# Transformer block: gated recurrence, attention, and product-key expert layer

A Trainium2 kernel in Tile, and a series of changes to it. Each change is traced through the code, then its result is given.

The kernel processes 512 tokens as four tiles of 128, with one `Front` object for tile 0 in plain float32 and a second for tiles 1 to 3 that splits each operand of its weight products into two float32r halves. Each `Front` streams its weights through the `w` tiles (the first loads alternate units into `wh` and `wl` instead), runs the recurrence, the attention and the gates, and in `post` leaves normalised activations and routing queries. Tiles 0 and 3 take their expert `u` rows by GpSimd gathers that a `Pump` called `rows` spreads over the weight loads and the blocks of `hidden`, while tiles 1 and 2 compute all expert columns densely in `hidden`. Tiles 1, 2 and 0 apply the `v` rows densely through gate matrices that `scatter_steps` builds from `pk` and `pk3`, and tile 3 gathers its `v` rows. Tile inserts every semaphore wait from the traced order of reads and writes and from manual dependencies, and a tag's slot passes on when all accesses of the earlier tile are done.

## The inputs

The reference program's inputs, by name, type and shape:

~~~text
x: float32 [1, 512, 1024]
norm1_g: float32 [1, 1024]
w_in: float32 [1, 1024, 6400]
hg_norm_g: float32 [1, 128]
hg_lb_logits: float32 [2, 512]
q_norm_g: float32 [1, 64]
k_norm_g: float32 [1, 64]
w_branch_a: float32 [1, 512, 1024]
w_branch_b: float32 [1, 256, 1024]
w_out: float32 [1, 1024, 1024]
norm2_g: float32 [1, 1024]
peer_wq: float32 [1, 1024, 1024]
peer_subkeys: float32 [1, 8, 2, 128, 64]
peer_u: float32 [1, 16384, 1024]
peer_v: float32 [1, 16384, 1024]
~~~

## The kernel

This version passes the check below. Parts that the changes do not touch are left out, as marked.

~~~python
from contextlib import ExitStack
import concourse.bass as bass
import concourse.tile as tile
from concourse import mybir
from concourse.masks import make_identity
from concourse._compat import with_exitstack
F32 = mybir.dt.float32
F32R = mybir.dt.float32r
BF16 = mybir.dt.bfloat16
I32 = mybir.dt.int32
U32 = mybir.dt.uint32
AF = mybir.ActivationFunctionType
ALU = mybir.AluOpType
AX = mybir.AxisListType
PSUM = bass.MemoryType.PSUM
P = 128
S = 512
D = 1024
KC = D // P
NM = 384
HG_HEADS = 4
CH = 64
NR, RQ = 4, 32
NKEY = 128
PH = 8
TOPK = 16
EPS = 1e-6
BIG = 3.0e38
NEG = -1.0e30
RND = 12582912.0
RUNS = [TOPK // (a + 1) for a in range(TOPK)]
NCAND = sum(RUNS)
UG = (0, 3)
UD = (1, 2)
VD = (1, 2, 0)
NU = len(UD) * P
GT = 16
NGT = len(VD) * P // GT
GB = 8
LPOOL = 5
ROWS_F = 2.6
NPRE, RING = 72, 56
LDVE = 3
ROUTE1, ROUTE2, SCAT_H = 12, 30, 2
GS, EGB = 4, 2
ACT3 = {0: (0, 4, 8, 12), 1: (0, 4, 8, 12), 2: (0, 4, 8)}
ROWS_H, ROWS_D = 0.6, 1.9
UK, WBUFS, WSBUFS, ATB = 4, 2, 4, 2
C_G1, C_HGN, C_LB, C_QG, C_KG, C_END = 0, 8, 9, 17, 18, 19
M_ATT, M_HG, M_END = 0, 512, 640
W_IN, W_AB, W_OUT, W_Q, W_END = 0, 25, 29, 33, 37
@with_exitstack
def kernel_body(ctx: ExitStack, tc: tile.TileContext, x, wst, par, cst, cols, g2, keys, u, v, ut, vr, out):
    nc = tc.nc
    const = ctx.enter_context(tc.tile_pool(name="const", bufs=1, side="left"))
    ident = const.tile([P, P], F32, name="ident")
    make_identity(nc, ident)
    eps = const.tile([P, 2], F32, name="eps")
    nc.vector.memset(eps[:, 0:1], EPS)
    nc.vector.memset(eps[:, 1:2], 64 * EPS)
    root = const.tile([P, 1], F32, name="root")
# ... lines 62 to 64 left out
    wp = fctx.enter_context(tc.tile_pool(name="wp", bufs=WBUFS, side="right"))
    wsp = fctx.enter_context(tc.tile_pool(name="wsp", bufs=WSBUFS, side="right"))
    hp = fctx.enter_context(tc.tile_pool(name="hp", bufs=1, side="right"))
    fp = fctx.enter_context(tc.tile_pool(name="fp", bufs=1, side="right"))
    sp = fctx.enter_context(tc.tile_pool(name="sp", bufs=2, side="right"))
    ps = fctx.enter_context(tc.tile_pool(name="ps", bufs=3, space=PSUM, side="right"))
    psb = fctx.enter_context(tc.tile_pool(name="psb", bufs=3, space=PSUM, side="right"))
    pvg = ctx.enter_context(tc.tile_pool(name="pvg", bufs=1, space=PSUM, side="left"))
    def halves(hi, lo, x, eng=None):
        nc.scalar.activation(hi, x, AF.Copy)
        (eng or nc.vector).tensor_tensor(out=lo, in0=x, in1=hi.bitcast(F32), op=ALU.subtract)
        return hi, lo
    def accumulate(out, ws, xs, cut, w_stays, k0=0, last=KC - 1):
        for k, w in enumerate(ws, k0):
            if isinstance(w, tuple):
                x = xs[0][:, k], xs[1][:, k]
                ops = [(w[0], x[0]), (w[0], x[1]), (w[1], x[0])]
            else:
                ops = [(w, xs[:, k])]
            for i, (w, x) in enumerate(ops):
                l, r = (w[:, cut], x) if w_stays else (x[:, cut], w)
                nc.tensor.matmul(out, l, r, start=(k == 0 and i == 0), stop=(k == last and i == len(ops) - 1))
    par_sb = fp.tile([P, C_END], F32, name="par_sb")
    nc.scalar.dma_start(out=par_sb, in_=par)
    cst_sb = fp.tile([P, M_END], BF16, name="cst_sb")
    nc.scalar.dma_start(out=cst_sb, in_=cst)
    hsel = fp.tile([P, 2], F32, name="hsel")
# ... lines 92 to 94 left out
    reset = fp.tile([P, NM], F32, name="reset")
    nc.vector.memset(reset, 1.0)
    nc.vector.memset(reset.rearrange("p (c s) -> p c s", s=CH)[:, :, 0:1], 0.0)
    lbt = fp.tile([P, 6, HG_HEADS], F32, name="lbt")
    lg = par_sb[:, C_LB:C_LB + 8].rearrange("p (r h) -> p r h", r=2)
    lb, oml = lbt[:, 4], lbt[:, 5]
    kT = fp.tile([P, 6, S], F32, name="kT")
    va = fp.tile([P, S // P, 4, 64], F32, name="va")
    vres = fp.tile([P, 2, 4, 4, 64], F32, name="vres")
    states = [sp.tile([P, HG_HEADS, P], F32, name="state", bufs=3)]
    nc.vector.memset(states[0], 0.0)
    def by_residue(tokens):
        return tokens.rearrange("p c (q r) -> p c r q", r=NR)
    def rstd_of(dst, ss, n):
        nc.scalar.activation(dst, ss, AF.Sqrt, bias=eps[:, 0:1], scale=1.0 / n)
        nc.vector.reciprocal(dst, dst)
    class Front:
        def __init__(self, tiles, split, after_unit):
            self.tiles, self.split, self.after_unit = tiles, split, after_unit
            n = self.n = len(tiles)
            N = self.N = n * P
            self.t0 = tiles[0] * P
            self.units = 0
            hT = hp.tile([P, KC, NM], F32R if split else F32, name="hT")[:, :, :N]
            lT = hp.tile([P, KC, NM], F32R, name="xl")[:, :, :N] if split else None
            g1 = par_sb[:, C_G1:C_G1 + KC]
            xs = hp.tile([P, NM // P, D], F32, name="pairB")
            for t in range(n):
                xn = xs[:, t]
                nc.sync.dma_start(out=xn, in_=x[self.t0 + t * P:self.t0 + (t + 1) * P])
                r = self.rstd(xn)
                self.last_norm = nc.vector.tensor_scalar(xn, xn, r, None, op0=ALU.mult)
                tk = slice(t * P, (t + 1) * P)
                for c in range(0, KC, 4):
                    pt = ps.tile([P, 4, P], F32, name="pt")
                    for k in range(4):
                        nc.tensor.transpose(pt[:, k], xn[:, (c + k) * P:(c + k + 1) * P], ident)
                    gain = g1[:, c:c + 4, None].to_broadcast([P, 4, P])
                    if split:
                        xg = sp.tile([P, 4, P], F32, name="pT")
                        nc.vector.tensor_mul(xg, pt, gain)
                        halves(hT[:, c:c + 4, tk], lT[:, c:c + 4, tk], xg)
                    else:
                        nc.vector.tensor_mul(hT[:, c:c + 4, tk], pt, gain)
            self.hT = (hT, lT) if split else hT
        def rstd(self, xt):
            scr = sp.tile([P, D], BF16, name="s2")
            st = sp.tile([P, 2], F32, name="st")
            nc.scalar.activation(scr, xt, AF.Square, accum_out=st[:, 0:1])
            rstd_of(st[:, 1:2], st[:, 0:1], D)
            return st[:, 1:2]
        def slot(self, i, ks):
            src = lambda k, n: wst[i][:, k * 256:(k + n) * 256].rearrange("p (k c) -> p k c", k=n)
            for k0 in range(ks.start, ks.stop, UK):
                n = min(UK, ks.stop - k0)
                if not self.split and k0 % (2 * UK):
                    for j in range(0, n, 2):
                        w = wsp.tile([P, 2, 256], F32, name="wl" if j else "wh")
                        nc.sync.dma_start(out=w, in_=src(k0 + j, 2))
                        yield k0 + j - ks.start, [w[:, k] for k in range(2)]
                    continue
                w = wp.tile([P, UK, 256], F32, name="w")
                self.after_unit(nc.sync.dma_start(out=w[:, :n], in_=src(k0, n)))
                if not self.split:
                    yield k0 - ks.start, [w[:, k] for k in range(n)]
                    continue
                for j in range(0, n, 2):
                    h = halves(wsp.tile([P, 2, 256], F32R, name="wh"), wsp.tile([P, 2, 256], F32R, name="wl"), w[:, j:j + 2],
                               nc.gpsimd if self.units % LPOOL == 0 and ks.stop - ks.start == KC and i < W_OUT else nc.vector)
                    self.units += 1
                    yield k0 + j - ks.start, [tuple(a[:, k] for a in h) for k in range(2)]
        def products(self, i, ks, x, outs, w_stays):
            last = ks.stop - ks.start - 1
            units = []
            for k0, ws in self.slot(i, ks):
                units.append((k0, ws))
                for out, cut, alone in outs:
                    if alone:
                        accumulate(out, ws, x, cut, w_stays, k0, last)
            for out, cut, alone in outs:
                for k0, ws in units if not alone else ():
                    accumulate(out, ws, x, cut, w_stays, k0, last)
        def proj_T(self, i, x=None, ks=slice(0, KC)):
            outs = [psb.tile([P, 512], F32, name="pp")[:, :self.N] for _ in range(2)]
            self.products(i, ks, self.hT if x is None else x, [(pt, slice(j * P, (j + 1) * P), True) for j, pt in enumerate(outs)], True)
            return enumerate(outs)
        def proj_N(self, i, x=None):
            outs, parts = [], []
            for t0 in range(0, self.n, 2):
                m = min(2, self.n - t0)
                pt = psb.tile([P, 2, 256], F32, name="pp")[:, :m]
                parts += [(pt[:, t], slice((t0 + t) * P, (t0 + t + 1) * P), t == 0) for t in range(m)]
                outs.append((slice(t0, t0 + m), pt))
            self.products(i, slice(0, KC), self.hT if x is None else x, parts, False)
            return outs
        def proj_hgrn(self):
            N, n = self.N, self.n
            pa = hp.tile([P, 2, HG_HEADS, NM], F32, name="pairA")[:, :, :, :N]
            pb = hp.tile([P, 2, HG_HEADS, NM], F32, name="pairB")[:, :, :, :N]
            sq, kk, lf, G2 = pa[:, 0], pa[:, 1], pb[:, 0], pb[:, 1]
            vs = hp.tile([P, 2, NM // P, 512], F32, name="vs")
# ... lines 196 to 209 left out
            G = chunks(G2)
            for hd in range(HG_HEADS):
                nc.vector.tensor_tensor_scan(G2[:, hd], reset[:, :N], lf[:, hd], 0.0, op0=ALU.mult, op1=ALU.add)
            eG = const.tile([P, KC * NU], F32, name="hH")[:, :HG_HEADS * N].rearrange("p (h n) -> p h n", n=N)
            self.dec = sp.tile([P, HG_HEADS, NM // CH], F32, name="dec")
# ... lines 215 to 231 left out
            ya = lambda n: const.tile([P, KC * NU], F32R if self.split else F32, name=n)[:, :HG_HEADS * N].rearrange(
                "p (h n) -> p h n", n=N)
            self.yaT = (ya("hH"), ya("hL")) if self.split else ya("hH")
        def hgrn(self, t):
# ... lines 236 to 238 left out
            pt = ps.tile([P, HG_HEADS, P], F32, name="pt")
            for hd in range(HG_HEADS):
                nc.tensor.transpose(pt[:, hd], ksT[:, hd, tk], ident)
            ks = sp.tile([P, HG_HEADS, P], F32, name="ks", bufs=1)
            nc.scalar.activation(ks, pt, AF.Copy)
            pa = ps.tile([P, HG_HEADS, P], F32, name="pt")
            for hd in range(HG_HEADS):
                nc.tensor.matmul(pa[:, hd], ki[:, hd, tk], qd[:, hd, tk], start=True, stop=True)
            at = sp.tile([P, HG_HEADS, P], F32, name="at", bufs=ATB)
# ... lines 248 to 250 left out
            for c in range(P // CH):
# ... lines 252 to 254 left out
                pu = ps.tile([P, HG_HEADS, P], F32, name="pt")
                for hd in range(HG_HEADS):
                    nc.tensor.matmul(pu[:, hd], ks[cs, hd], vt[cs, t, hd * P:(hd + 1) * P], start=True, stop=True)
                new = sp.tile([P, HG_HEADS, P], F32, name="state", bufs=3)
# ... lines 259 to 263 left out
            po = ps.tile([P, HG_HEADS, P], F32, name="pt")
# ... lines 265 to 269 left out
            ss = sp.tile([P, 2, HG_HEADS], F32, name="ss")
            scr = sp.tile([P, P], BF16, name="scr2", bufs=1)
# ... lines 272 to 274 left out
            ya = sp.tile([P, HG_HEADS, P], F32, name="ks", bufs=1)
# ... lines 276 to 278 left out
            py = ps.tile([P, HG_HEADS, P], F32, name="pt")
# ... lines 280 to 288 left out
        def proj_attn(self):
# ... lines 290 to 292 left out
            for b in range(3):
                vt = None if b == 0 else sp.tile([P, NM // P, 4, 64], F32, name="s2")
# ... lines 295 to 300 left out
            for b in range(3):
                s2 = sp.tile([P, NM // P, 4, 64], F32, name="s2")
                rk = sp.tile([P, 2, NM // P, 4], F32, name="rk")
                kn = sp.tile([P, NM // P, 4, 64], F32, name="s2")
# ... lines 305 to 311 left out
                for j in range(2):
                    pk2 = ps.tile([P, NM // P, P], F32, name="pt")
# ... lines 314 to 317 left out
            qy = hp.tile([P, KC, NM], F32, name="vs")[:, :, :N]
            self.qT, self.ybT = qy[:, :6].rearrange("p c (t r q) -> p c t r q", r=NR, q=RQ), qy[:, 6:]
            if self.split:
                self.ybT = [hp.tile([P, 2, NM], F32R, name=f"yb{i}")[:, :, :N] for i in range(2)]
            self.rq = sp.tile([P, NM // P, 12], F32, name="rqn", bufs=1)[:, :n]
            pq = pvg.tile([P, 512], F32, name="vg")
            pq = pq[:, :n * 12].rearrange("p (t n) -> p t n", t=n)
            for b in range(3):
                s2 = sp.tile([P, 2, NM // P, NR, RQ], F32, name="s2")
# ... lines 327 to 336 left out
        def attn(self, t):
            T = self.tiles[t]
            tk = slice(t * P, (t + 1) * P)
            yb = sp.tile([P, 4, 64], F32, name="yb", bufs=1)
            po = pvg.tile([P, 512], F32, name="vg")[:, :256].rearrange("p (n e) -> p n e", e=64)
# ... lines 342 to 344 left out
            for hh in range(4):
                pt = ps.tile([P, 512], F32, name="pt")
                sc = sp.tile([P, 512], F32, name="at", bufs=ATB)
                m3 = sp.tile([P, 2], F32, name="m3")
# ... lines 349 to 370 left out
                pt = ps.tile([P, 4, P], F32, name="pt")
                pT = sp.tile([P, 4, P], F32, name="pT")
# ... lines 373 to 377 left out
                if n0 == 2 and w1 == P:
                    nc.scalar.activation(pT, pt, AF.Copy)
                else:
                    nc.scalar.activation(pT[:, :n0], pt[:, :n0], AF.Copy)
                    nc.scalar.activation(pT[:w1, 2:], pt[:w1, 2:], AF.Copy)
                for i in range(n0):
                    nc.tensor.matmul(po[:, hh], pT[:, i], va[:, j0 + i, hh], start=(i == 0), stop=False)
                for g in (1, 2):
                    for r in range(NR):
                        rs = slice(r * RQ, (r + 1) * RQ)
                        nc.tensor.matmul(po[rs, hh], pT[:w1, 1 + g, rs], vres[:w1, g - 1, r, hh], start=False,
                                         stop=(g == 2), tile_position=(0, r * RQ))
                nc.vector.tensor_scalar(yb[:, hh], po[:, hh], m3[:, 1:2], None, op0=ALU.mult)
            pt = ps.tile([P, 4, P], F32, name="pt")
            ybf = yb.rearrange("p n e -> p (n e)")
            for i in range(2):
                nc.tensor.transpose(pt[:, i], ybf[:, i * P:(i + 1) * P], ident)
            pt = pt[:, :2].rearrange("p c (r q) -> p c r q", q=RQ)
            if self.split:
                halves(*(by_residue(y[:, :, tk]) for y in self.ybT), pt)
            else:
                nc.scalar.activation(by_residue(self.ybT[:, :, tk]), pt, AF.Copy)
        def proj_gates(self):
            self.ga = hp.tile([P, KC, NM], F32, name="pairA")[:, :, :self.N]
            self.gb = hp.tile([P, KC, NM], F32, name="pairB")[:, :, :self.N]
            for i, dst in enumerate((self.ga, self.gb)):
                for b in range(4):
                    for j, pt in self.proj_T(W_IN + 17 + 4 * i + b):
                        nc.scalar.activation(dst[:, 2 * b + j], pt, AF.Copy)
            with tc.issue_after(self.last_exp.ins):
                for dst in (self.ga, self.gb):
                    for b in range(4):
                        nc.scalar.activation(dst[:, 2 * b:2 * b + 2], dst[:, 2 * b:2 * b + 2], AF.Sigmoid)
        def post(self):
            ga, gb, N, n = self.ga, self.gb, self.N, self.n
            mT = ga
            if self.split:
                mT = [hp.tile([P, KC, NM], F32R, name=m)[:, :, :N] for m in ("hT", "xl")]
            for g, ks, y in ((ga, slice(0, 4), self.yaT), (gb, slice(4, 6), self.ybT)):
                for b in range(4):
                    c = slice(2 * b, 2 * b + 2)
                    for j, pt in self.proj_T(W_AB + b, y, ks):
                        nc.vector.tensor_mul(g[:, 2 * b + j], pt, g[:, 2 * b + j])
                    if g is gb:
                        (nc.vector if self.split else nc.gpsimd).tensor_tensor(out=ga[:, c], in0=ga[:, c], in1=gb[:, c], op=ALU.add)
                        if self.split:
                            halves(mT[0][:, c], mT[1][:, c], ga[:, c])
            g2b = fp.tile([P, 6 * S], F32, name="kT") if self.split else const.tile([P, KC * NU], F32, name="hL")
            g2b = g2b[:, :D]
            nc.sync.dma_start(out=g2b, in_=bass.AP(tensor=g2.tensor, offset=g2.offset, ap=[[0, P], [1, D]]))
            xt = hp.tile([P, NM // P, D], F32, name="pairB")[:, :n]
            ss = sp.tile([P, NM // P, 5], F32, name="ssx", bufs=1)[:, :n]
            scr = sp.tile([P, 256], BF16, name="scrx", bufs=1)
            nc.sync.dma_start(out=xt, in_=x[self.t0:self.t0 + N].rearrange("(t p) d -> p t d", p=P))
            for b in range(4):
                for ts, pt in self.proj_N(W_OUT + b, mT):
                    xs = xt[:, ts, b * 256:(b + 1) * 256]
                    nc.vector.tensor_add(xs, pt, xs)
                    for t in range(ts.start, ts.stop):
                        nc.scalar.activation(scr, xt[:, t, b * 256:(b + 1) * 256], AF.Square, accum_out=ss[:, t, b:b + 1])
                if b == 2:
                    nc.scalar.activation(root, ss[:, 0, b:b + 1], AF.Sqrt)
            nc.vector.tensor_reduce(out=ss[:, :, 4], in_=ss[:, :, :4], axis=AX.X, op=ALU.add)
            rstd_of(ss[:, :, 4], ss[:, :, 4], D)
            h2T = hp.tile([P, KC, NM], F32R if self.split else F32, name="vs")[:, :, :N]
            if self.split:
                h2T = h2T, hp.tile([P, KC, NM], F32R, name="xl")[:, :, :N]
                hu = self.hu = [const.tile([P, KC * NU], F32R, name=m).rearrange("p (k n) -> p k n", k=KC) for m in ("hH", "hL")]
            h2s = hp.tile([P, NM // P, D], F32, name="pairA")
            for t, T in enumerate(self.tiles):
                h2 = h2s[:, t]
                if T in UG:
                    h2 = h2g[T] = const.tile([P, D], F32, name="h2g")
                self.last_h2 = nc.vector.scalar_tensor_tensor(h2, xt[:, t], ss[:, t, 4:5], g2b, op0=ALU.mult, op1=ALU.mult)
                for c in range(0, KC, 4):
                    pt = ps.tile([P, 4, P], F32, name="pt")
                    for k in range(4):
                        nc.tensor.transpose(pt[:, k], h2[:, (c + k) * P:(c + k + 1) * P], ident)
                    tk = slice(t * P, (t + 1) * P)
                    if self.split:
                        halves(*(h[:, c:c + 4, tk] for h in h2T), pt)
                    else:
                        nc.scalar.activation(h2T[:, c:c + 4, tk], pt, AF.Copy)
                    if T in UD:
                        d0 = UD.index(T) * P
                        halves(*(h[:, c:c + 4, d0:d0 + P] for h in hu), pt)
                nc.sync.dma_start(out=out[T * P:(T + 1) * P], in_=xt[:, t])
            rqs = [rq_pool.tile([P, PH, P], F32, name="rq") for _ in range(n)]
            for b in range(4):
                for j, pt in self.proj_T(W_Q + b, h2T):
                    for t in range(n):
                        nc.scalar.activation(rqs[t][:, 2 * b + j], pt[:, t * P:(t + 1) * P], AF.Copy)
            return rqs
    def top16(vals, ids, src):
        w = src.shape[-1]
        rest = rt.tile([P, NKEY], F32, name="rest")
        nc.vector.max(out=vals[:, 0:8], in_=src)
        nc.vector.max_index(out=ids[:, 0:8], in_max=vals[:, 0:8], in_values=src)
        nc.vector.match_replace(out=rest[:, :w], in_to_replace=vals[:, 0:8], in_values=src, imm_value=-BIG)
        nc.vector.max(out=vals[:, 8:16], in_=rest[:, :w])
        nc.vector.max_index(out=ids[:, 8:16], in_max=vals[:, 8:16], in_values=rest[:, :w])
    bank = [0]
    def route_bank(T):
        bank[0] += 1
        pt = pvg.tile([P, 512], F32, name="vg") if T and bank[0] % 2 else pr.tile([P, 512], F32, name="pr")
        return pt.rearrange("p (n k) -> p n k", k=NKEY)
    def thirds(i, x):
        w, dst = pk3[:, i], pk[:, i, 2:]
        nc.vector.tensor_copy(dst[:, 0], x)
        nc.vector.tensor_tensor(out=w, in0=x, in1=dst[:, 0], op=ALU.subtract)
        nc.vector.tensor_copy(dst[:, 1], w)
        nc.vector.tensor_tensor(out=w, in0=w, in1=dst[:, 1], op=ALU.subtract)
        nc.vector.tensor_copy(dst[:, 2], w)
    def routing(T, rq):
        gate = gates[:, T]
        full = rt.tile([P, P], F32, name="full")
        sv = rt.tile([P, PH, TOPK], F32, name="sv")
        for b in range(0, PH, 4):
            tv = rt.tile([P, 4, 2, TOPK], F32, name="tv")
            ti = rt.tile([P, 4, 2, TOPK], U32, name="ti")
            for f in range(2):
# ... lines 499 to 502 left out
                ssb = rt.tile([P, 4, NKEY], F32, name="ssb")
# ... lines 504 to 506 left out
            tf = rt.tile([P, 4, 2, TOPK], F32, name="tf")
            nc.vector.tensor_copy(tf, ti)
            nc.vector.tensor_scalar(tf[:, :, 0], tf[:, :, 0], float(NKEY), None, op0=ALU.mult)
            cs = rt.tile([P, 4, NCAND], F32, name="cs")
            ci = rt.tile([P, 4, NCAND], F32, name="ci")
# ... lines 512 to 525 left out
            si = rt.tile([P, 4, TOPK], U32, name="si")
            sf = rt.tile([P, 4, TOPK], BF16, name="sf")
            idf = rt.tile([P, 4, TOPK], F32, name="idf")
# ... lines 529 to 533 left out
            for n in range(4):
                eq = rt.tile(shp, BF16, name="eq")
                sel = rt.tile(shp, F32, name="sel", bufs=2)
# ... lines 537 to 542 left out
                if T in UG:
                    hn = slice((b + n) * TOPK, (b + n + 1) * TOPK)
                    nc.vector.tensor_copy(idx[:, UG.index(T), hn], idf[:, n])
            hs = slice(b * TOPK, (b + 4) * TOPK)
            idff = idf.rearrange("p h k -> p (h k)")
            nc.vector.tensor_copy(full[:, hs], idff)
        gt = gate.rearrange("p (h k) -> p h k", k=TOPK)
        gs = rt.tile([P, 2, PH], F32, name="gs")
        nc.vector.tensor_tensor(out=gt, in0=sv, in1=sv[:, :, 0:1].to_broadcast([P, PH, TOPK]), op=ALU.subtract)
        nc.scalar.activation(gt, gt, AF.Exp)
        nc.vector.tensor_reduce(out=gs[:, 0], in_=gt, axis=AX.X, op=ALU.add)
        nc.vector.reciprocal(gs[:, 1], gs[:, 0])
        nc.vector.tensor_tensor(out=gt, in0=gt, in1=gs[:, 1, :, None].to_broadcast([P, PH, TOPK]), op=ALU.mult)
        if T in VD:
            pt = route_bank(T)
            i12 = rt.tile([P, 4, NKEY], F32, name="ssb")
            nc.vector.tensor_scalar(i12[:, 0], full, 1.0 / NKEY, -63.5 / NKEY, op0=ALU.mult, op1=ALU.add)
            nc.vector.tensor_scalar(i12[:, 0], i12[:, 0], RND, RND, op0=ALU.add, op1=ALU.subtract)
            nc.vector.scalar_tensor_tensor(i12[:, 1], i12[:, 0], -float(NKEY), full, op0=ALU.mult, op1=ALU.add)
            for j in range(2):
                nc.tensor.transpose(pt[:, 1 + j], i12[:, j], ident)
            nc.vector.tensor_copy(pk[:, VD.index(T), 0:2], pt[:, 1:3])
            if T in UD:
                nc.tensor.transpose(pt[:, 3], gate, ident)
                thirds(VD.index(T), pt[:, 3])
    nrow, behind = [0], []
    def row(index, src):
        pool, name = row_places[nrow[0] % len(row_places)]
        nrow[0] += 1
        r = pool.tile([P, D], F32, name=name)
        d = nc.gpsimd.indirect_dma_start(out=r, out_offset=None, in_=src,
                                         in_offset=bass.IndirectOffsetOnAxis(ap=index, axis=0))
        if behind:
            tc.add_manual_dep(d.ins, behind[0].ins.name, mybir.DependencyInfo(
                mybir.DependencyClass.Sync, mybir.DependencyReason.DATA), reason="a row's turn")
        return r
    def u_steps(T):
        g = UG.index(T)
        for j in range(P):
            r = row(idx[:, g, j:j + 1], u)
            nc.vector.scalar_tensor_tensor(r, r, 1.0, h2g[T], op0=ALU.mult, op1=ALU.mult,
                                           accum_out=hid[:, g, j:j + 1])
            yield 1
        with tc.high_priority():
            nc.scalar.activation(hid[:, g], hid[:, g], AF.Gelu)
            nc.vector.tensor_mul(hid[:, g], hid[:, g], gates[:, T])
            if T in VD:
                pt = pvg.tile([P, 512], F32, name="vg")
                nc.tensor.transpose(pt[:, :P], hid[:, g], ident)
                thirds(VD.index(T), pt[:, :P])
    def v_steps(T):
        g = UG.index(T)
        acc = const.tile([P, D], F32, name="h2g")
        for j in range(P):
            r = row(idx[:, g, j:j + 1], v)
            if j == 0:
                nc.vector.tensor_scalar(acc, r, hid[:, g, j:j + 1], None, op0=ALU.mult)
            else:
                nc.vector.scalar_tensor_tensor(acc, r, hid[:, g, j:j + 1], acc, op0=ALU.mult, op1=ALU.add)
            yield 1
        x1r = gat.tile([P, D], F32, name="row")
        nc.sync.dma_start(out=x1r, in_=out[T * P:(T + 1) * P])
        nc.vector.tensor_add(x1r, acc, x1r)
        nc.sync.dma_start(out=out[T * P:(T + 1) * P], in_=x1r)
    dram = ctx.enter_context(tc.tile_pool(name="dram", bufs=1, space=bass.MemoryType.DRAM))
    g_d = dram.tile([P, NGT, NKEY, GT], F32, name="g_d")
    def scatter_steps(T, bank):
        for i in range(0, P, GT):
            gi = VD.index(T) * (P // GT) + i // GT
            Gx = gb.tile([P, NKEY, GT], F32, name="Gx", bufs=2)
            for k in range(0, GT, GS):
                e = pk[:, VD.index(T), :, None, i + k:i + k + GS]
                e12 = gb.tile([P, 2, NKEY, GS], BF16, name="e12", bufs=2)
                nc.vector.tensor_tensor(out=e12, in0=iota[:, None].to_broadcast([P, 2, NKEY, GS]),
                                        in1=e[:, 0:2].to_broadcast([P, 2, NKEY, GS]), op=ALU.is_equal)
                eg = gb.tile([P, 3, NKEY, GS], BF16, name="eg", bufs=EGB)
                n = 2 if k in ACT3[T] else 3
                nc.vector.tensor_tensor(out=eg[:, :n], in0=e12[:, 1:2].to_broadcast([P, n, NKEY, GS]),
                                        in1=e[:, 2:2 + n].to_broadcast([P, n, NKEY, GS]), op=ALU.mult)
                if n == 2:
                    for q in range(GS):
                        nc.scalar.activation(eg[:, 2, :, q], e12[:, 1, :, q], AF.Copy,
                                             scale=pk3[:, VD.index(T), i + k + q:i + k + q + 1])
                for q0 in range(0, GS, 4):
                    pt = bank().rearrange("p (n k) -> p n k", k=NKEY)
                    for q in range(4):
                        for j in range(3):
                            nc.tensor.matmul(pt[:, q], e12[:, 0, :, q0 + q], eg[:, j, :, q0 + q],
                                             start=(j == 0), stop=(j == 2))
                    nc.scalar.activation(Gx[:, :, k + q0:k + q0 + 4].rearrange("p i t -> p t i"), pt, AF.Copy)
            nc.sync.dma_start(out=g_d[:, gi, GB:], in_=Gx[:, GB:])
            nc.gpsimd.tensor_copy(Gcs[0][:, gi], Gx[:, :GB])
            yield 1
    class Pump:
        def __init__(self):
            self.queue, self.credit, self.done = [], 0.0, 0
        def add(self, steps):
            self.queue.append(steps)
        def __call__(self, n):
            self.credit += n
            while self.credit > 0 and self.queue:
                k = next(self.queue[0], None)
                if k is None:
                    self.queue.pop(0)
                else:
                    self.credit -= k
                    self.done += k
            if not self.queue:
                self.credit = 0.0
    rows, scat = Pump(), Pump()
    rq_pool = ctx.enter_context(tc.tile_pool(name="rq", bufs=3, side="left"))
    keys_sb = rq_pool.tile([P, PH, NKEY], F32, name="keys_sb", bufs=1)
    def mixers(f):
        f.proj_hgrn()
        for t in range(f.n):
            f.hgrn(t)
        f.proj_attn()
        for t in range(f.n):
            f.attn(t)
        f.proj_gates()
    f = Front(UG[:1], False, lambda load: None)
    with tc.issue_after(f.last_norm.ins):
        nc.vector.tensor_tensor(out=lbt[:, 0], in0=lg[:, 0], in1=lg[:, 1], op=ALU.max)
        nc.vector.tensor_sub(lbt[:, 1], lg[:, 0], lbt[:, 0])
# ... lines 667 to 670 left out
        nc.vector.tensor_mul(lbt[:, 4], lbt[:, 1], lbt[:, 3])
        nc.vector.tensor_scalar(lbt[:, 5], lbt[:, 4], -1.0, 1.0, op0=ALU.mult, op1=ALU.add)
    mixers(f)
    with tc.issue_after(f.last_exp.ins):
        nc.scalar.dma_start(out=keys_sb, in_=keys)
    rq0, = f.post()
    TILE = dict(reuse_waits="tile")
    gat = ctx.enter_context(tc.tile_pool(name="gat", bufs=1, side="left", **TILE))
    idx = gat.tile([P, len(UG), P], I32, name="idx", bufs=1)
    iota = gat.tile([P, NKEY, GS], BF16, name="iota", bufs=1)
    nc.scalar.dma_start(out=iota, in_=cols)
    gates = gat.tile([P, S // P, P], F32, name="gates", bufs=1)
    hid = gat.tile([P, len(UG), P], F32, name="hid", bufs=1)
    pk = gat.tile([P, len(VD), 5, P], BF16, name="pk", bufs=1)
    pk3 = gat.tile([P, len(VD), P], F32, name="pk3", bufs=1)
    rctx = ctx.enter_context(ExitStack())
    rt = rctx.enter_context(tc.tile_pool(name="rt", bufs=1, side="left", **TILE))
    pr = rctx.enter_context(tc.tile_pool(name="pr", bufs=1, space=PSUM, side="left"))
    row_places = [(rq_pool, "rq")] * 3 + [(gat, "row")]
    def background(load):
        rows(min(ROWS_F, P - rows.done))
    f = Front(tuple(range(1, 4)), True, background)
    routing(0, rq0)
    rows.add(u_steps(UG[0]))
    mixers(f)
    rows(2 * P)
    rq1, rq2, rq3 = f.post()
    hH, hL = f.hu
    fctx.close()
    dp = ctx.enter_context(tc.tile_pool(name="dp", bufs=1, side="right", **TILE))
    rx = ctx.enter_context(tc.tile_pool(name="rx", bufs=3, side="right", **TILE))
    us = ctx.enter_context(tc.tile_pool(name="us", bufs=2, side="right", **TILE))
    row_places[:] = [(rx, "rowx")] * 3 + [(gat, "row")]
    pre, pre4 = [], [None]
    Gcs = [dp.tile([P, NGT, GB, GT], F32, name="Gc")]
    def hidden(b, pool):
        if RING <= b < NPRE:
            if (b - RING) % 4 == 0:
                pre4[0] = rq_pool.tile([P, 4, NU], F32, name="rq") if b - RING < 12 else rq_pool.tile([P, 4, NU], F32, name="keys_sb", bufs=1)
            dst = pre4[0][:, (b - RING) % 4]
        else:
            dst = dp.tile([P, NU], F32, name="pre", bufs=RING)
        pre.append(dst)
        ub = us.tile([P, KC, P], F32, name="ub")
        nc.sync.dma_start(out=ub, in_=ut[b].rearrange("p (k i) -> p k i", k=KC))
        ubs = halves(us.tile([P, KC, P], F32R, name="uh"), us.tile([P, KC, P], F32R, name="ul"), ub,
                     nc.gpsimd if b < NPRE and b % LDVE else nc.vector)
        pt = pool.tile([P, NU], F32, name="ph")
        accumulate(pt, [tuple(a[:, k] for a in ubs) for k in range(KC)], (hH, hL), slice(None), True)
        return nc.scalar.activation(dst, pt, AF.Gelu)
    with tc.tile_pool(name="gb", bufs=1, side="left", **TILE) as gb, \
            tc.tile_pool(name="php", bufs=3, space=PSUM, side="right") as php, \
            tc.tile_pool(name="pg", bufs=3, space=PSUM, side="right") as pg:
        pg_bank = lambda: pg.tile([P, 512], F32, name="pg")
        scat.add(scatter_steps(0, pg_bank))
        routing(3, rq3)
        rows.add(u_steps(3))
        for b in range(NPRE):
            if b == ROUTE1:
                routing(1, rq1)
                scat.add(scatter_steps(1, pg_bank))
            if b == ROUTE2:
                routing(2, rq2)
                scat.add(scatter_steps(2, pg_bank))
            behind[:] = [hidden(b, php)]
            rows(ROWS_H)
            if b % SCAT_H == 0:
                scat(1)
        scat(P)
    rows.add(v_steps(3))
    rctx.close()
    ph = ctx.enter_context(tc.tile_pool(name="ph", bufs=1, space=PSUM, side="left", **TILE))
    vs = ctx.enter_context(tc.tile_pool(name="vs", bufs=2, side="left", **TILE))
    pacc = ctx.enter_context(tc.tile_pool(name="pacc", bufs=1, space=PSUM, side="right", **TILE))
    ngu = NU // GT
    acc = [[pacc.tile([P, 512], F32, name=f"acc{t}{c}") for c in range(2)] for t in range(len(VD))]
    for b in range(NKEY):
        if b % GB == 0:
            Gc = Gcs[0]
            if b:
                Gc = (vs if b // GB % 2 else dp).tile([P, NGT, GB, GT], F32, name="Gc", bufs=1)
                nc.sync.dma_start(out=Gc, in_=g_d[:, :, b:b + GB])
        a = pre[b]
        gsl = Gc[:, :, b % GB]
        nc.vector.tensor_mul(gsl[:, :ngu], a.rearrange("p (g t) -> p g t", t=GT), gsl[:, :ngu])
        aH, aL = halves(vs.tile([P, NGT, GT], F32R, name="ah"), vs.tile([P, NGT, GT], F32R, name="al"), gsl)
        vb = vs.tile([P, D], F32, name="vb", bufs=3)
        nc.sync.dma_start(out=vb, in_=vr[b])
        vH = vs.tile([P, D], F32R, name="vh")
        behind[:] = [nc.scalar.activation(vH, vb, AF.Copy)]
        vL = vs.tile([P, D], F32R, name="vl")
# ... lines 762 to 771 left out
    for t, T in enumerate(VD):
        x1r = gat.tile([P, D], F32, name="row")
# ... lines 774 to 778 left out
def layout(inputs):
# ... lines 780 to 782 left out
    def cols(w, n):
        k = w.shape[0] // P
        return w.reshape(k, P, w.shape[1] // n, n).transpose(2, 1, 0, 3).reshape(w.shape[1] // n, P, k * n)
# ... lines 786 to 789 left out
    par = np.concatenate([f("norm1_g")[0].reshape(KC, P).T, f("hg_norm_g")[0].reshape(P, 1),
                          f("hg_lb_logits").reshape(2, HG_HEADS, P).transpose(2, 0, 1).reshape(P, 8),
                          np.tile(f("q_norm_g")[0], 2).reshape(P, 1), np.tile(f("k_norm_g")[0], 2).reshape(P, 1)], axis=1)
# ... lines 793 to 810 left out
def build(arrays):
    import concourse.bacc as bacc
    nc = bacc.Bacc("TRN2", target_bir_lowering=False, num_devices=1)
    args = {k: nc.dram_tensor(f"in_{k}_dram", a.shape, mybir.dt.from_np(a.dtype), kind="ExternalInput").ap()
            for k, a in arrays.items()}
    out = nc.dram_tensor("out_0_dram", (S, D), F32, kind="ExternalOutput").ap()
    with tile.TileContext(nc, schedule_with_timeline_sim=True) as tc:
        kernel_body(tc, **args, out=out)
    return nc
def kernel(**inputs):
    from concourse.bass_utils import run_bass_kernel_spmd
    arrays = layout(inputs)
    nc = build(arrays)
    r = run_bass_kernel_spmd(nc, [{f"in_{k}_dram": a for k, a in arrays.items()}], core_ids=[0])
    return r.results[0]["out_0_dram"].reshape(1, S, D)
~~~

## The check

Each version is built for the chip and then run in the instruction-level simulator with its race detector on. The run must end, and the outputs must be finite and agree with the reference within bounds. A version can fail by a data race (a PSUM bank conflict among them), a semaphore race, a deadlock, NaN or inf, wrong values, a read of memory that it has not written, or a refusal by the build. The simulator fills memory that was never written with NaN and refuses most reads of bytes that still belong to an earlier tile. Tile gives a tile its slot at its first write; tiles of one tag take their slots in the order in which the code first writes them, while other ready work may be reordered; a deadlock over slots is found when the kernel is built.

## Change 1, to the kernel above

~~~diff
--- before.py
+++ after.py
@@ -38,13 +38,14 @@
 NGT = len(VD) * P // GT
 GB = 8
 LPOOL = 5
-ROWS_F = 2.6
+ROWS_F = 1.8
 NPRE, RING = 72, 56
-LDVE = 3
+SPLIT = 3
 ROUTE1, ROUTE2, SCAT_H = 12, 30, 2
 GS, EGB = 4, 2
 ACT3 = {0: (0, 4, 8, 12), 1: (0, 4, 8, 12), 2: (0, 4, 8)}
 ROWS_H, ROWS_D = 0.6, 1.9
+UBUFS = 3
 UK, WBUFS, WSBUFS, ATB = 4, 2, 4, 2
 C_G1, C_HGN, C_LB, C_QG, C_KG, C_END = 0, 8, 9, 17, 18, 19
 M_ATT, M_HG, M_END = 0, 512, 640
@@ -408,7 +409,7 @@
                 for dst in (self.ga, self.gb):
                     for b in range(4):
                         nc.scalar.activation(dst[:, 2 * b:2 * b + 2], dst[:, 2 * b:2 * b + 2], AF.Sigmoid)
-        def post(self):
+        def post(self, before_h2=lambda: None):
             ga, gb, N, n = self.ga, self.gb, self.N, self.n
             mT = ga
             if self.split:
@@ -444,6 +445,7 @@
                 h2T = h2T, hp.tile([P, KC, NM], F32R, name="xl")[:, :, :N]
                 hu = self.hu = [const.tile([P, KC * NU], F32R, name=m).rearrange("p (k n) -> p k n", k=KC) for m in ("hH", "hL")]
             h2s = hp.tile([P, NM // P, D], F32, name="pairA")
+            before_h2()
             for t, T in enumerate(self.tiles):
                 h2 = h2s[:, t]
                 if T in UG:
@@ -688,18 +690,18 @@
     pr = rctx.enter_context(tc.tile_pool(name="pr", bufs=1, space=PSUM, side="left"))
     row_places = [(rq_pool, "rq")] * 3 + [(gat, "row")]
     def background(load):
+        behind[:] = [load]
         rows(min(ROWS_F, P - rows.done))
     f = Front(tuple(range(1, 4)), True, background)
     routing(0, rq0)
     rows.add(u_steps(UG[0]))
     mixers(f)
-    rows(2 * P)
-    rq1, rq2, rq3 = f.post()
+    rq1, rq2, rq3 = f.post(lambda: rows(2 * P))
     hH, hL = f.hu
     fctx.close()
     dp = ctx.enter_context(tc.tile_pool(name="dp", bufs=1, side="right", **TILE))
     rx = ctx.enter_context(tc.tile_pool(name="rx", bufs=3, side="right", **TILE))
-    us = ctx.enter_context(tc.tile_pool(name="us", bufs=2, side="right", **TILE))
+    us = ctx.enter_context(tc.tile_pool(name="us", bufs=UBUFS, side="right", **TILE))
     row_places[:] = [(rx, "rowx")] * 3 + [(gat, "row")]
     pre, pre4 = [], [None]
     Gcs = [dp.tile([P, NGT, GB, GT], F32, name="Gc")]
@@ -713,15 +715,20 @@
         pre.append(dst)
         ub = us.tile([P, KC, P], F32, name="ub")
         nc.sync.dma_start(out=ub, in_=ut[b].rearrange("p (k i) -> p k i", k=KC))
-        ubs = halves(us.tile([P, KC, P], F32R, name="uh"), us.tile([P, KC, P], F32R, name="ul"), ub,
-                     nc.gpsimd if b < NPRE and b % LDVE else nc.vector)
         pt = pool.tile([P, NU], F32, name="ph")
-        accumulate(pt, [tuple(a[:, k] for a in ubs) for k in range(KC)], (hH, hL), slice(None), True)
+        if b < NPRE and b % SPLIT:
+            accumulate(pt, [ub[:, k] for k in range(KC)], h32, slice(None), True)
+        else:
+            ubs = halves(us.tile([P, KC, P], F32R, name="uh", bufs=1), us.tile([P, KC, P], F32R, name="ul", bufs=1), ub)
+            accumulate(pt, [tuple(a[:, k] for a in ubs) for k in range(KC)], (hH, hL), slice(None), True)
         return nc.scalar.activation(dst, pt, AF.Gelu)
-    with tc.tile_pool(name="gb", bufs=1, side="left", **TILE) as gb, \
+    with tc.tile_pool(name="hw", bufs=1, side="right", **TILE) as hw, \
+            tc.tile_pool(name="gb", bufs=1, side="left", **TILE) as gb, \
             tc.tile_pool(name="php", bufs=3, space=PSUM, side="right") as php, \
             tc.tile_pool(name="pg", bufs=3, space=PSUM, side="right") as pg:
         pg_bank = lambda: pg.tile([P, 512], F32, name="pg")
+        h32 = hw.tile([P, KC, NU], F32, name="h32")
+        nc.vector.tensor_tensor(out=h32, in0=hH.bitcast(F32), in1=hL.bitcast(F32), op=ALU.add)
         scat.add(scatter_steps(0, pg_bank))
         routing(3, rq3)
         rows.add(u_steps(3))
~~~

The change moves the flush `rows(2 * P)` into `post`, ties each gather in `background` to the latest weight load, and has `hidden` multiply unsplit `ub` by a new float32 `h32` for most early blocks. Two things are to be checked: whether every read of `h2g[0]` by `u_steps(0)` precedes the next `h2g` tile's first write, and whether `h32` is whole and allocated at every use.

`rows(2 * P)` adds 256 credit and `u_steps(0)` has 128 steps, so the callback traces every step still queued and then the tail with `thirds`. `before_h2()` stands ahead of `for t, T in enumerate(self.tiles):`, and tile 3's `h2g` is first written at `t` = 2 of that loop. Each gather needs only `idx`, a row slot and `behind[0]`, which at the flush is the last `W_OUT` load. No load or matmul up to that point reads a gathered row or tile 3's `h2g`, so all reads of `h2g[0]` can finish and its single slot frees.

For `UD = (1, 2)`, `d0` is 0 and 128 and `c` is 0 and 4, so `halves` fills all 8 × 256 columns of `hH` and `hL`. One Vector add writes the whole of `h32` from them, and the matmuls depend on that write. Pool `hw` stays open across `for b in range(NPRE):`. The test `b < NPRE and b % SPLIT` admits 48 blocks, all inside that loop, and every later block takes the `halves` branch, which never touches `h32`.

Verdict: it passes the check.

Result: the version passed the check.

## Change 2, on top of change 1

~~~diff
--- before.py
+++ after.py
@@ -445,7 +445,6 @@
                 h2T = h2T, hp.tile([P, KC, NM], F32R, name="xl")[:, :, :N]
                 hu = self.hu = [const.tile([P, KC * NU], F32R, name=m).rearrange("p (k n) -> p k n", k=KC) for m in ("hH", "hL")]
             h2s = hp.tile([P, NM // P, D], F32, name="pairA")
-            before_h2()
             for t, T in enumerate(self.tiles):
                 h2 = h2s[:, t]
                 if T in UG:
~~~

The change deletes the call `before_h2()` from `post`, so the callback `lambda: rows(2 * P)` is still passed but never run. Two things are to be checked: whether no read of `h2g[0]` left in `u_steps(0)` depends on work that follows the first write of tile 3's `h2g`, and whether `thirds` writes tile 0's part of `pk` and `pk3` before `scatter_steps(0, pg_bank)` reads it.

`background` adds 1.8 credit per weight load, or the number of steps left where that is smaller. Ahead of the `W_Q` slots come 25 × 2 `W_IN`, 8 `W_AB` and 8 `W_OUT` loads, 66 in all. The stored 1.8 lies just above 9/5, so 66 loads trace 119 steps, 70 trace 127, and the fifth `W_Q` load, which adds only 1, traces the 128th.

That step reads `h2g[0]`, and its gather waits for the fifth load through `behind[0]`. Tag `h2g` has one slot, so tile 3's first write waits for that read. The fifth load needs one of two `w` slots, held by the third and fourth loads. Their `halves` need `wh`, whose four slots hold the pairs of the first two loads. Those pairs are read by matmuls over all 384 columns of `h2T`, the last 128 of which come from tile 3's `h2g`. The circle is closed.

Credit is then about -1, and the first `rows(ROWS_H)` lifts it only to -0.4. `thirds` is therefore untraced when the first `scat(1)` reads tile 0's `pk` and `pk3`. This second fault needs a run, and the deadlock already stops the build.

Verdict: it deadlocks.

Result: the version deadlocked.

~~~text
DeadlockException: Deadlock detected!
Tile w_6081 (needed by I-6082, InstDMACopy from kernel.py::158) is waiting for a slot of tag 'w' (without tag= or offset=, a tile's tag is its name) of pool 'wp' (bufs=2); all of that tag's slots are held by w_5985, w_6029.
Tile wh_5997 (needed by I-5999, InstActivation from kernel.py::75) is waiting for a slot of tag 'wh' (without tag= or offset=, a tile's tag is its name) of pool 'wsp' (bufs=4); all of that tag's slots are held by wh_5901, wh_5917, wh_5945, wh_5961.
Tile h2g_5867 (needed by I-5868, InstTensorScalarPtr from kernel.py::452) is waiting for a slot of tag 'h2g' (without tag= or offset=, a tile's tag is its name) of pool 'const' (bufs=1); all of that tag's slots are held by h2g_1193.
[cut]
~~~

## Change 3, to the kernel above

~~~diff
--- before.py
+++ after.py
@@ -74,7 +74,7 @@
         nc.scalar.activation(hi, x, AF.Copy)
         (eng or nc.vector).tensor_tensor(out=lo, in0=x, in1=hi.bitcast(F32), op=ALU.subtract)
         return hi, lo
-    def accumulate(out, ws, xs, cut, w_stays, k0=0, last=KC - 1):
+    def accumulate(out, ws, xs, cut, w_stays, k0=0, last=KC - 1, opens=True):
         for k, w in enumerate(ws, k0):
             if isinstance(w, tuple):
                 x = xs[0][:, k], xs[1][:, k]
@@ -83,7 +83,7 @@
                 ops = [(w, xs[:, k])]
             for i, (w, x) in enumerate(ops):
                 l, r = (w[:, cut], x) if w_stays else (x[:, cut], w)
-                nc.tensor.matmul(out, l, r, start=(k == 0 and i == 0), stop=(k == last and i == len(ops) - 1))
+                nc.tensor.matmul(out, l, r, start=(opens and k == 0 and i == 0), stop=(k == last and i == len(ops) - 1))
     par_sb = fp.tile([P, C_END], F32, name="par_sb")
     nc.scalar.dma_start(out=par_sb, in_=par)
     cst_sb = fp.tile([P, M_END], BF16, name="cst_sb")
@@ -143,18 +143,12 @@
             nc.scalar.activation(scr, xt, AF.Square, accum_out=st[:, 0:1])
             rstd_of(st[:, 1:2], st[:, 0:1], D)
             return st[:, 1:2]
-        def slot(self, i, ks):
-            src = lambda k, n: wst[i][:, k * 256:(k + n) * 256].rearrange("p (k c) -> p k c", k=n)
+        def slot(self, i, ks=slice(0, KC)):
             for k0 in range(ks.start, ks.stop, UK):
                 n = min(UK, ks.stop - k0)
-                if not self.split and k0 % (2 * UK):
-                    for j in range(0, n, 2):
-                        w = wsp.tile([P, 2, 256], F32, name="wl" if j else "wh")
-                        nc.sync.dma_start(out=w, in_=src(k0 + j, 2))
-                        yield k0 + j - ks.start, [w[:, k] for k in range(2)]
-                    continue
                 w = wp.tile([P, UK, 256], F32, name="w")
-                self.after_unit(nc.sync.dma_start(out=w[:, :n], in_=src(k0, n)))
+                load = nc.sync.dma_start(out=w[:, :n], in_=wst[i][:, k0 * 256:(k0 + n) * 256].rearrange("p (k c) -> p k c", k=n))
+                self.after_unit(load)
                 if not self.split:
                     yield k0 - ks.start, [w[:, k] for k in range(n)]
                     continue
~~~

The change makes the unsplit `Front` load all its weights through the `w` tiles, no longer placing alternate units in `wh` and `wl`, and gives `accumulate` an `opens` argument defaulting to true. Two things are to be checked: whether the matmuls reading a `w` tile never depend on a load that needs its slot, and whether each yielded offset and slice still pairs the right weights with `xs`.

`Front(UG[:1], False, lambda load: None)` has one tile, so `proj_N` makes a single part with `t == 0` and `proj_T` marks both outputs `True`. In `products` every output is thus `alone`, and the matmuls of a unit are traced before the next load. Tag `w` has two slots, so the third load waits for the first unit's matmuls. Those need their own load, the activations and a `pp` bank that earlier results vacate. None of these needs a later load, so the slots always turn over.

With `UK` = 4, `slice(0, KC)` yields offsets 0 and 4 with four slices each, `slice(0, 4)` yields 0 with four, and `slice(4, 6)` yields 0 with two. `accumulate` counts `k` from that offset, so `xs[:, k]` meets chunk `k`, and the two chunks of `slice(4, 6)` meet the two of `self.ybT`. The source columns `k0 * 256` to `(k0 + n) * 256` match what `src` gave, and only the `n` loaded slices are yielded. No caller passes `opens`, so `start` keeps its former value.

Verdict: it passes the check.

Result: the version passed the check.

## Change 4, to the kernel above

~~~diff
--- before.py
+++ after.py
@@ -160,7 +160,7 @@
                     continue
                 for j in range(0, n, 2):
                     h = halves(wsp.tile([P, 2, 256], F32R, name="wh"), wsp.tile([P, 2, 256], F32R, name="wl"), w[:, j:j + 2],
-                               nc.gpsimd if self.units % LPOOL == 0 and ks.stop - ks.start == KC and i < W_OUT else nc.vector)
+                               nc.gpsimd if self.units % LPOOL == 0 else nc.vector)
                     self.units += 1
                     yield k0 + j - ks.start, [tuple(a[:, k] for a in h) for k in range(2)]
         def products(self, i, ks, x, outs, w_stays):
@@ -419,7 +419,7 @@
                     for j, pt in self.proj_T(W_AB + b, y, ks):
                         nc.vector.tensor_mul(g[:, 2 * b + j], pt, g[:, 2 * b + j])
                     if g is gb:
-                        (nc.vector if self.split else nc.gpsimd).tensor_tensor(out=ga[:, c], in0=ga[:, c], in1=gb[:, c], op=ALU.add)
+                        nc.gpsimd.tensor_add(ga[:, c], ga[:, c], gb[:, c])
                         if self.split:
                             halves(mT[0][:, c], mT[1][:, c], ga[:, c])
             g2b = fp.tile([P, 6 * S], F32, name="kT") if self.split else const.tile([P, KC * NU], F32, name="hL")
~~~

The change sends every fifth weight split in `slot` to GpSimd for all weights, and does the sum of `ga` and `gb` in `post` on GpSimd for both fronts. Two things are to be checked: whether every operand of the operations moved to GpSimd lies in SBUF, and whether the GpSimd writes of `ga` and `wl` complete before their readers without a circular wait involving queued gathers.

The moved subtraction reads `w[:, j:j + 2]` from pool `wp` and `wh` from `wsp`, and writes `wl` in `wsp`. The moved sum reads `ga` and `gb` and writes `ga`; these are tiles `pairA` and `pairB` of `hp`. All these pools are in SBUF. The PSUM tile `pt` is read only by `nc.vector.tensor_mul` before the sum, so the Trainium skill's PSUM rule that GpSimd has no access there is kept.

`W_IN` units already met the old condition, so the new GpSimd splits belong to `W_AB`, `W_OUT` and `W_Q`: 12 + 16 + 16 units, of which at most nine qualify. All of them, and the moved sums, are traced in the second `Front`'s `post`, after `rows(2 * P)` has emptied the queue of gathers. Each gather waits only for `idx` and a row slot, since `behind` is still empty, and that slot is freed by a Vector read against `h2g[0]`, or by `routing(0, rq0)` where `rq0` held it. None of these depends on the moved writes of `wl` or `ga`. Waits therefore run one way, and Tile's dependencies hold the matmuls and `halves` behind the GpSimd writes of `wl` and `ga`.

Verdict: it passes the check.

Result: the version passed the check.

## Change 5, to the kernel above

~~~diff
--- before.py
+++ after.py
@@ -570,11 +570,8 @@
         pool, name = row_places[nrow[0] % len(row_places)]
         nrow[0] += 1
         r = pool.tile([P, D], F32, name=name)
-        d = nc.gpsimd.indirect_dma_start(out=r, out_offset=None, in_=src,
-                                         in_offset=bass.IndirectOffsetOnAxis(ap=index, axis=0))
-        if behind:
-            tc.add_manual_dep(d.ins, behind[0].ins.name, mybir.DependencyInfo(
-                mybir.DependencyClass.Sync, mybir.DependencyReason.DATA), reason="a row's turn")
+        nc.gpsimd.indirect_dma_start(out=r, out_offset=None, in_=src,
+                                     in_offset=bass.IndirectOffsetOnAxis(ap=index, axis=0))
         return r
     def u_steps(T):
         g = UG.index(T)
@@ -586,10 +583,6 @@
         with tc.high_priority():
             nc.scalar.activation(hid[:, g], hid[:, g], AF.Gelu)
             nc.vector.tensor_mul(hid[:, g], hid[:, g], gates[:, T])
-            if T in VD:
-                pt = pvg.tile([P, 512], F32, name="vg")
-                nc.tensor.transpose(pt[:, :P], hid[:, g], ident)
-                thirds(VD.index(T), pt[:, :P])
     def v_steps(T):
         g = UG.index(T)
         acc = const.tile([P, D], F32, name="h2g")
~~~

The change removes the manual dependency of each gather in `row` on `behind[0]`, and removes the transpose of `hid` and the `thirds` call at the end of `u_steps`. Two things are to be checked: whether each gather still waits for its index and its slot's last reader, and whether the parts of `pk` and `pk3` that `scatter_steps` reads are written for every tile in `VD`.

A gather names `idx[:, g, j:j + 1]` as its offsets and a fresh row tile as its output. Tile derives the wait for `routing`'s copy into `idx` from the first, and the wait for the accesses of the slot's previous tile from the second. The removed dependency only delayed a gather to a chosen turn, so this place holds.

`VD = (1, 2, 0)` puts tile 0 at index 2. `routing` writes `pk[:, VD.index(T), 0:2]` for every tile in `VD`, but calls `thirds` only under `if T in UD:`, that is for tiles 1 and 2. The deleted lines of `u_steps` held the only other call, so `pk3[:, 2]` and `pk[:, 2, 2:]` have no writer.

`scatter_steps(0, pg_bank)` starts with `k` = 0, which is in `ACT3[0]`, so `n` is 2. Its ScalarE activation takes `scale=pk3[:, VD.index(T), i + k + q:i + k + q + 1]`; it needs `e12` and fills `eg[:, 2]`, bytes that the Vector multiplication over `pk` does not write. That activation reads `pk3` where nothing was ever stored. The multiplication's operand is unwritten by the same deletion.

Verdict: it reads memory that it has not written, or goes out of bounds.

Result: the version read memory that it had not written, or went out of bounds.

~~~text
RuntimeError: Attempt to read data for sbuf tensor pk3_1322 (id: 186) accessed memory that's uninitialized
~~~
